# Re-assignment of the buffers that hold layer 1's second modulation weight block, with a new load order for it and for the two latent down-projection chunks

A Trainium2 kernel in raw Bass, reviewed for correctness before it was run.

## The reference

~~~python
import math
import jax, jax.numpy as jnp
from jax import lax
import numpy as np
D_MODEL = 1024
BATCH = 1
SEQ = 256
DEPTH = 2
A_HEAD_DIM = 64
A_HEADS = D_MODEL // A_HEAD_DIM
DILATED_PAIRS = ((128, 1), (512, 4), (2048, 16))
DBLK = 128
MLA_HEADS = D_MODEL // 64
Q_RANK = 3 * D_MODEL // 8
KV_RANK = D_MODEL // 4
NOPE_DIM = 64
ROPE_DIM = 32
QK_DIM = NOPE_DIM + ROPE_DIM
V_DIM = 64
QBLK = 128
ROPE_THETA = 10000.0
N_EXPERTS = 64
N_GROUPS = 8
TOPK_GROUPS = 4
TOP_K = 6
EXPERT_DIM = D_MODEL // 4
SHARED_DIM = D_MODEL // 4
ROUTED_SCALE = 2.5
EXPERT_BLOCK = 256
NORM_EPS = 1e-6
kernel_name = 'yoco_dilated_mla_moe_adaln_block'
def _layer_split():
    n_a = (DEPTH + 1) // 2
    return n_a, DEPTH - n_a
def rms_norm(x, g):
    x32 = x.astype(jnp.float32)
    y = x32 * lax.rsqrt(jnp.mean(x32 * x32, axis=-1, keepdims=True) + NORM_EPS)
    return (y * g.astype(jnp.float32)).astype(x.dtype)
def apply_rope(t, pos):
    half = t.shape[-1] // 2
    inv = jnp.power(ROPE_THETA, -jnp.arange(half, dtype=jnp.float32) / half)
    ang = pos.astype(jnp.float32)[..., None] * inv
    cos = jnp.cos(ang)[:, :, None, :]
    sin = jnp.sin(ang)[:, :, None, :]
    t1 = t[..., :half].astype(jnp.float32)
    t2 = t[..., half:].astype(jnp.float32)
    return jnp.concatenate([t1 * cos - t2 * sin, t1 * sin + t2 * cos], axis=-1).astype(t.dtype)
def alibi_slopes(n_heads):
    return jnp.exp2(-8.0 * jnp.arange(1, n_heads + 1, dtype=jnp.float32) / n_heads)
def dilated_branch(q, k, v, pos, slopes, dil, span):
    B, S, H, Dh = q.shape
    L = S // dil
    nb = -(-L // DBLK)
    Lp = nb * DBLK
    def residues(t):
        return jnp.swapaxes(t.reshape((B, L, dil) + t.shape[2:]), 1, 2)
    def pad_len(t, front, back):
        widths = [(0, 0)] * t.ndim
        widths[2] = (front, back)
        return jnp.pad(t, widths)
    def key_windows(t):
        t = pad_len(t, DBLK, Lp - L).reshape((B, dil, nb + 1, DBLK) + t.shape[3:])
        return jnp.concatenate([t[:, :, :-1], t[:, :, 1:]], axis=3)
    qb = pad_len(residues(q), 0, Lp - L).reshape(B, dil, nb, DBLK, H, Dh)
    kw = key_windows(residues(k))
    vw = key_windows(residues(v))
    pr = residues(pos)
    pq = pad_len(pr, 0, Lp - L).reshape(B, dil, nb, DBLK)
    pk = key_windows(pr)
    s = jnp.einsum('brnqhd,brnkhd->brnhqk', qb, kw,
                   preferred_element_type=jnp.float32) * (Dh ** -0.5)
    rel = (pq[..., :, None] - pk[..., None, :]).astype(jnp.float32)
    s = s - slopes[:, None, None] * rel[:, :, :, None]
    a_idx = jnp.arange(DBLK)[:, None]
    c_idx = jnp.arange(2 * DBLK)[None, :]
    dist = a_idx - c_idx + DBLK
    key_idx = jnp.arange(nb)[:, None, None] * DBLK + c_idx[None] - DBLK
    valid = (dist >= 0) & (dist <= span) & (key_idx >= 0)
    s = jnp.where(valid[:, None], s, -jnp.inf)
    m = jnp.max(s, axis=-1, keepdims=True)
    p = jnp.exp(s - m)
    l = jnp.sum(p, axis=-1)
    o = jnp.einsum('brnhqk,brnkhd->brnqhd', p.astype(v.dtype), vw,
                   preferred_element_type=jnp.float32)
    o = o / jnp.moveaxis(l, 3, 4)[..., None]
    lse = jnp.moveaxis(m[..., 0] + jnp.log(l), 3, 4)
    def back(t):
        rest = t.shape[4:]
        t = t.reshape((B, dil, Lp) + rest)[:, :, :L]
        return jnp.swapaxes(t, 1, 2).reshape((B, S) + rest)
    return back(o), back(lse)
def dilated_attention(h, pos, w_qkv, q_norm, k_norm, w_o):
    B, S, _ = h.shape
    qkv = (h @ w_qkv).reshape(B, S, 3, A_HEADS, A_HEAD_DIM)
    q = rms_norm(qkv[:, :, 0], q_norm)
    k = rms_norm(qkv[:, :, 1], k_norm)
    v = qkv[:, :, 2]
    slopes = alibi_slopes(A_HEADS)
    outs, lses = [], []
    for win, dil in DILATED_PAIRS:
        o_b, lse_b = dilated_branch(q, k, v, pos, slopes, dil, win // dil)
        outs.append(o_b)
        lses.append(lse_b)
    wts = jax.nn.softmax(jnp.stack(lses), axis=0)
    o = jnp.einsum('gbsh,gbshd->bshd', wts, jnp.stack(outs))
    return o.reshape(B, S, A_HEADS * A_HEAD_DIM).astype(h.dtype) @ w_o
def shared_kv(x, c, pos, kv_ada_w, kv_ada_b, kv_norm_g, kv_w_down, kv_latent_norm,
              kv_w_uk, kv_w_uv, kv_k_norm):
    B, S, _ = x.shape
    mod = jax.nn.silu(c) @ kv_ada_w + kv_ada_b
    shift, scale = jnp.split(mod, 2, axis=-1)
    h = rms_norm(x, kv_norm_g) * (1.0 + scale[:, None]) + shift[:, None]
    down = h @ kv_w_down
    c_kv = rms_norm(down[..., :KV_RANK], kv_latent_norm)
    k_pe = down[..., KV_RANK:]
    k_nope = (c_kv @ kv_w_uk).reshape(B, S, MLA_HEADS, NOPE_DIM)
    v = (c_kv @ kv_w_uv).reshape(B, S, MLA_HEADS, V_DIM)
    k = jnp.concatenate(
        [k_nope, jnp.broadcast_to(k_pe[:, :, None, :], (B, S, MLA_HEADS, ROPE_DIM))], axis=-1)
    k = rms_norm(k, kv_k_norm)
    k = jnp.concatenate([k[..., :NOPE_DIM], apply_rope(k[..., NOPE_DIM:], pos)], axis=-1)
    return k, v
def mla_attention(h, k, v, pos, w_dq, q_latent_norm, w_uq, q_norm, w_o):
    B, S, _ = h.shape
    c_q = rms_norm(h @ w_dq, q_latent_norm)
    q = (c_q @ w_uq).reshape(B, S, MLA_HEADS, QK_DIM)
    q = rms_norm(q, q_norm)
    q = jnp.concatenate([q[..., :NOPE_DIM], apply_rope(q[..., NOPE_DIM:], pos)], axis=-1)
    nq = S // QBLK
    qb = jnp.moveaxis(q.reshape(B, nq, QBLK, MLA_HEADS, QK_DIM), 1, 0)
    key_pos = jnp.arange(S)
    def block(args):
        qi, start = args
        s = jnp.einsum('bqhd,bkhd->bhqk', qi, k,
                       preferred_element_type=jnp.float32) * (QK_DIM ** -0.5)
        mask = (start + jnp.arange(QBLK))[:, None] >= key_pos[None, :]
        p = jax.nn.softmax(jnp.where(mask, s, -jnp.inf), axis=-1)
        return jnp.einsum('bhqk,bkhd->bqhd', p.astype(v.dtype), v)
    o = lax.map(block, (qb, jnp.arange(nq) * QBLK))
    o = jnp.moveaxis(o, 0, 1).reshape(B, S, MLA_HEADS * V_DIM)
    return o @ w_o
def swiglu(x, w_gu, w_dn):
    g, u = jnp.split(x @ w_gu, 2, axis=-1)
    return (jax.nn.silu(g) * u) @ w_dn
def routed_experts(xf, idx, wts, w_gu, w_dn):
    N, D = xf.shape
    E = w_gu.shape[0]
    K = idx.shape[1]
    A = N * K
    e = idx.reshape(-1)
    tok = jnp.repeat(jnp.arange(N, dtype=jnp.int32), K)
    w = wts.reshape(-1)
    order = jnp.argsort(e, stable=True)
    e_s, tok_s, w_s = e[order], tok[order], w[order]
    counts = jnp.bincount(e, length=E)
    padded = ((counts + EXPERT_BLOCK - 1) // EXPERT_BLOCK) * EXPERT_BLOCK
    pad_end = jnp.cumsum(padded)
    pad_start = pad_end - padded
    raw_start = jnp.cumsum(counts) - counts
    dest = pad_start[e_s] + jnp.arange(A) - raw_start[e_s]
    nblk = (A + E * (EXPERT_BLOCK - 1) + EXPERT_BLOCK - 1) // EXPERT_BLOCK
    P = nblk * EXPERT_BLOCK
    buf_tok = jnp.full((P,), N, dtype=jnp.int32).at[dest].set(tok_s)
    buf_w = jnp.zeros((P,), jnp.float32).at[dest].set(w_s.astype(jnp.float32))
    blk_e = jnp.minimum(
        jnp.searchsorted(pad_end, jnp.arange(nblk) * EXPERT_BLOCK, side='right'), E - 1)
    x_pad = jnp.concatenate([xf, jnp.zeros((1, D), xf.dtype)], axis=0)
    def step(acc, inp):
        t, wb, ei = inp
        y = swiglu(x_pad[t], w_gu[ei], w_dn[ei])
        return acc.at[t].add(y.astype(jnp.float32) * wb[:, None]), None
    acc, _ = lax.scan(step, jnp.zeros((N + 1, D), jnp.float32),
                      (buf_tok.reshape(nblk, EXPERT_BLOCK), buf_w.reshape(nblk, EXPERT_BLOCK), blk_e))
    return acc[:N].astype(xf.dtype)
def moe_ffn(h, w_router, router_bias, w_gate_up, w_down, shared_gate_up, shared_down):
    B, S, D = h.shape
    xf = h.reshape(-1, D)
    N = xf.shape[0]
    scores = jax.nn.sigmoid(jnp.einsum('nd,de->ne', xf, w_router,
                                       preferred_element_type=jnp.float32))
    sel = scores + router_bias.astype(jnp.float32)
    grp = sel.reshape(N, N_GROUPS, N_EXPERTS // N_GROUPS)
    gscore = jnp.sum(lax.top_k(grp, 2)[0], axis=-1)
    _, gidx = lax.top_k(gscore, TOPK_GROUPS)
    gmask = jnp.sum(jax.nn.one_hot(gidx, N_GROUPS), axis=1) > 0
    emask = jnp.repeat(gmask, N_EXPERTS // N_GROUPS, axis=1)
    _, idx = lax.top_k(jnp.where(emask, sel, -jnp.inf), TOP_K)
    w = jnp.take_along_axis(scores, idx, axis=1)
    w = w / jnp.sum(w, axis=-1, keepdims=True) * ROUTED_SCALE
    routed = routed_experts(xf, idx, w, w_gate_up, w_down)
    shared = swiglu(xf, shared_gate_up, shared_down)
    return (routed + shared).reshape(B, S, D)
def setup_inputs(seed: int = 0) -> dict:
    key = jax.random.key(seed)
    ks = jax.random.split(key, 40)
    ctr = [0]
    def nxt():
        ctr[0] += 1
        return ks[ctr[0] - 1]
    f32 = jnp.float32
    D = D_MODEL
    n_a, n_b = _layer_split()
    def w(shape, fan_in, scale=1.0):
        return jax.random.normal(nxt(), shape, f32) * (scale * fan_in ** -0.5)
    def gain(shape):
        return 1.0 + 0.05 * jax.random.normal(nxt(), shape, f32)
    def small(shape, s):
        return s * jax.random.normal(nxt(), shape, f32)
    x = jax.random.normal(nxt(), (BATCH, SEQ, D), f32)
    c = jax.random.normal(nxt(), (BATCH, D), f32)
    pos = (jnp.arange(SEQ, dtype=jnp.int32)[None, :]
           + jax.random.randint(nxt(), (BATCH, 1), 0, 64, dtype=jnp.int32))
    return {
        'x': x, 'c': c, 'pos': pos,
        'ada_w': w((DEPTH, D, 6 * D), D, 0.5),
        'ada_b': small((DEPTH, 6 * D), 0.05),
        'norm1_g': gain((DEPTH, D)),
        'norm2_g': gain((DEPTH, D)),
        'a_w_qkv': w((n_a, D, 3 * A_HEADS * A_HEAD_DIM), D),
        'a_q_norm': gain((n_a, A_HEAD_DIM)),
        'a_k_norm': gain((n_a, A_HEAD_DIM)),
        'a_w_o': w((n_a, A_HEADS * A_HEAD_DIM, D), A_HEADS * A_HEAD_DIM),
        'kv_ada_w': w((D, 2 * D), D, 0.5),
        'kv_ada_b': small((2 * D,), 0.05),
        'kv_norm_g': gain((D,)),
        'kv_w_down': w((D, KV_RANK + ROPE_DIM), D),
        'kv_latent_norm': gain((KV_RANK,)),
        'kv_w_uk': w((KV_RANK, MLA_HEADS * NOPE_DIM), KV_RANK),
        'kv_w_uv': w((KV_RANK, MLA_HEADS * V_DIM), KV_RANK),
        'kv_k_norm': gain((QK_DIM,)),
        'b_w_dq': w((n_b, D, Q_RANK), D),
        'b_q_latent_norm': gain((n_b, Q_RANK)),
        'b_w_uq': w((n_b, Q_RANK, MLA_HEADS * QK_DIM), Q_RANK),
        'b_q_norm': gain((n_b, QK_DIM)),
        'b_w_o': w((n_b, MLA_HEADS * V_DIM, D), MLA_HEADS * V_DIM),
        'moe_w_router': w((DEPTH, D, N_EXPERTS), D),
        'moe_router_bias': small((DEPTH, N_EXPERTS), 0.01),
        'moe_w_gate_up': w((DEPTH, N_EXPERTS, D, 2 * EXPERT_DIM), D),
        'moe_w_down': w((DEPTH, N_EXPERTS, EXPERT_DIM, D), EXPERT_DIM),
        'moe_shared_gate_up': w((DEPTH, D, 2 * SHARED_DIM), D),
        'moe_shared_down': w((DEPTH, SHARED_DIM, D), SHARED_DIM),
    }
def reference(x, c, pos, ada_w, ada_b, norm1_g, norm2_g, a_w_qkv, a_q_norm, a_k_norm, a_w_o,
              kv_ada_w, kv_ada_b, kv_norm_g, kv_w_down, kv_latent_norm, kv_w_uk, kv_w_uv,
              kv_k_norm, b_w_dq, b_q_latent_norm, b_w_uq, b_q_norm, b_w_o, moe_w_router,
              moe_router_bias, moe_w_gate_up, moe_w_down, moe_shared_gate_up, moe_shared_down):
    n_a, _ = _layer_split()
    cond = jax.nn.silu(c)
    k_sh = None
    v_sh = None
    for l in range(DEPTH):
        mod = cond @ ada_w[l] + ada_b[l]
        sh1, sc1, g1, sh2, sc2, g2 = [m[:, None, :] for m in jnp.split(mod, 6, axis=-1)]
        if l == n_a:
            k_sh, v_sh = shared_kv(x, c, pos, kv_ada_w, kv_ada_b, kv_norm_g, kv_w_down,
                                   kv_latent_norm, kv_w_uk, kv_w_uv, kv_k_norm)
        h = rms_norm(x, norm1_g[l]) * (1.0 + sc1) + sh1
        if l < n_a:
            y = dilated_attention(h, pos, a_w_qkv[l], a_q_norm[l], a_k_norm[l], a_w_o[l])
        else:
            j = l - n_a
            y = mla_attention(h, k_sh, v_sh, pos, b_w_dq[j], b_q_latent_norm[j], b_w_uq[j],
                              b_q_norm[j], b_w_o[j])
        x = x + g1 * y
        h = rms_norm(x, norm2_g[l]) * (1.0 + sc2) + sh2
        x = x + g2 * moe_ffn(h, moe_w_router[l], moe_router_bias[l], moe_w_gate_up[l],
                             moe_w_down[l], moe_shared_gate_up[l], moe_shared_down[l])
    return x
_drawn_inputs = setup_inputs
def setup_inputs(seed=0):
    import zlib
    import numpy as np
    out = dict(_drawn_inputs(seed))
    spreads = {}
    factors = {'kv_norm_g': 4.284,
     'kv_latent_norm': 3.358,
     'kv_k_norm': 5.584,
     'b_q_latent_norm': 4.97,
     'b_q_norm': 7.57}
    for name, (base, spread) in spreads.items():
        noise = np.random.default_rng([zlib.crc32(name.encode()), seed]).standard_normal(out[name].shape)
        drawn = base * np.exp(spread * noise) if base else spread * noise
        out[name] = __import__('jax').numpy.asarray(drawn.astype(out[name].dtype))
    for name, factor in factors.items():
        out[name] = (out[name] * factor).astype(out[name].dtype)
    return out
~~~

## The kernel before

This version passed the check below.

Parts that the change does not touch are left out, as marked.

~~~python
import itertools
from contextlib import ExitStack
import numpy as np
import concourse.bass as bass
from concourse import mybir
P = 128
F32 = mybir.dt.float32
F32R = mybir.dt.float32r
I32 = mybir.dt.int32
ALU = mybir.AluOpType
ACT = mybir.ActivationFunctionType
AX_X = mybir.AxisListType.X
N = 256
NT = N // P
D = 1024
KT = D // P
H = 16
HD = 64
QR = 384
KVR = 256
ROPE = 32
QK = HD + ROPE
QW = 4 * QK
E = 64
G = 8
TOPG = 4
TOPK = 6
FE = 256
ROUTED_SCALE = 2.5
THETA = 10000.0
EPS = 1e-6
C = 64
ADA = 4 * 512
FIXED = 5
OVER = 32
ITEMS = E + OVER
MASKED = -1e30
ORDER_PS, TABT_PS, PLACES, AT_PS, OVER_PS = 1, 2, 3, 4, 5
FLAGS_SB, TABT_SB, ONEHOT_SB = 1, 2, 3
PI = float(np.float32(3.1415925))
RING = 5
CH = 2048
SC = 3 * P
PASSES, PARTS, RANK_OF = [], [], []
# ... lines 45 to 60 left out
LAST_WIDE = FIXED + 17
# ... lines 62 to 76 left out
NP = len(PASSES)
SHARED_UP, SHARED_DOWN, RESIDUAL = 4, 6, 17
WHOLE, WHOLE_FROM = 2, 5
def positions(p):
    return sorted({position for _, _, position, _ in PASSES[p]})
PASS_OF = {j: p for p in range(NP) for j in positions(p)}
# ... lines 83 to 87 left out
EARLY_UNITS = ((("dn", 2, 0), 8), (("gu", 1, 0), 9), (("gu", 0, 1), 0), (("gu", 1, 1), 1), (("gu", 2, 0), 2), (("gu", 3, 0), 3),
               (("dn", 0, 0), 10), (("dn", 1, 0), 11))
LATE_UNITS = ((("gu", 0, 0), 18), (("gu", 2, 1), 4), (("gu", 3, 1), 5), (("gu", 4, 0), 6), (("gu", 4, 1), 7))
LAST_UNITS = ((("dn", 3, 0), 12), (("dn", 4, 0), 14))
UNITS = 19
ROWS_UNIT, RING_UNIT = 18, 17
ROUTER_UNIT, HT_UNIT, SECOND_UNIT = 16, 13, 15
PAIRS = 7
AT_END = {("dn", j, 0): u for j, u in zip(range(49, 60), (12, SECOND_UNIT, 14, HT_UNIT, ROUTER_UNIT, RING_UNIT, 14, 12, SECOND_UNIT, HT_UNIT,
                                                           ROUTER_UNIT))}
SHARED = ("dn", "shared", 0)
# ... lines 99 to 113 left out
def assign_units():
    turn_of = {turn: i for i, turn in enumerate(reading_order())}
    def turn_read(item):
# ... lines 117 to 119 left out
        return turn_of[("gu", PASS_OF[j], min(half, 1)) if kind == "gu" else ("dn", PASS_OF[j])]
    unit = dict(EARLY_UNITS + LATE_UNITS + LAST_UNITS)
    users = {u: [item] for item, u in unit.items()}
    signals = {u: [item] for item, u in unit.items()}
# ... lines 124 to 143 left out
UNIT, USERS, SIGNALS, LOADS = assign_units()
CO, _at = {}, 0
for _name, _n in (("ident", P), ("ones", P), ("quarters", 4), ("strips", 1), ("eps", 1), ("halfpi", 1),
                  ("tri", P), ("logcount", SC), ("causal", SC), ("slot1", 96), ("iota", OVER), ("inv", ROPE // 2), ("row", 1),
                  ("bonus_row", E), ("bonus_col", 1), ("rank_of", E)):
    CO[_name] = (_at, _at + _n)
    _at += _n
NCONST = _at
NCONST_A = CO["tri"][0]
# ... lines 153 to 158 left out
NROWS = _at
NROWS_B = NROWS - P
def constants():
# ... lines 162 to 178 left out
    put("iota", np.arange(OVER)[None, :])
    put("inv", np.power(np.float32(THETA), -np.arange(ROPE // 2, dtype=np.float32) / (ROPE // 2))[None, :])
    put("row", q)
    put("quarters", q == 32 * np.arange(4)[None, :])
# ... lines 183 to 186 left out
def build(nc: bass.Bass, t: dict, out: bass.AP):
    with ExitStack() as ctx:
        sems = {}
        def sem(name):
            if name not in sems:
                sems[name] = ctx.enter_context(nc.semaphore(name))
            return sems[name]
        def sb(name, shape, dt=F32, scope=ctx):
            return scope.enter_context(nc.sbuf_tensor(name, shape, dt))
        bank = [ctx.enter_context(nc.psum_tensor(f"bank{i}", [P, 512], F32)) for i in range(8)]
# ... lines 197 to 211 left out
        bias_row = sb("bias_row", [P, 2, E])
        ropeg = sb("ropeg", [P, 2, ROPE])
        pos_q = sb("pos_q", [P, NT], I32)
        pos_qf = sb("pos_qf", [P, NT])
# ... lines 216 to 220 left out
        small = sb("small", [P, 64])
        sincos = sb("sincos", [P, 2, NT, ROPE // 2])
        eps_c = cst[:, CO["eps"][0]:CO["eps"][1]]
        def const(name, rows=P):
# ... lines 225 to 230 left out
        with ExitStack() as att:
# ... lines 232 to 242 left out
            with ExitStack() as first:
# ... lines 244 to 247 left out
                srs = sb("srs", [P, 8, 8], scope=first)
                ang = sb("ang", [P, 4, NT, ROPE // 2], scope=first)
            with ExitStack() as heads:
                s_sb = sb("s_sb", [P, 4, SC], scope=heads)
# ... lines 252 to 254 left out
            with ExitStack() as second:
                q_sb = sb("q_sb", [P, NT, H, QK], scope=second)
                k_sb = sb("k_sb", [P, NT, H, QK], scope=second)
                kpe = sb("kpe", [P, NT, ROPE], scope=second)
                flat_kT = kT[:, :, :].rearrange("p h n -> p (h n)")
                at = [0]
                def in_kT(*shape):
# ... lines 262 to 265 left out
                    return v.rearrange(f"p ({' '.join(names)}) -> p {' '.join(names)}", **dict(zip(names, shape)))
                lat_kv = in_kT(NT, KVR)
                lat_q = in_kT(NT, QR)
                lat_kvT = in_kT(KVR // P, N)
                lat_qT = in_kT(QR // P, N)
                rt = in_kT(4, 256)
                hs_rs = in_kT(6, NT, H)
                rope_q = in_kT(4, NT, ROPE // 2)
            def hs_row(r):
                return hs_rs[:, r, :, :].rearrange("p t h -> p (t h)")
# ... lines 276 to 324 left out
            return ps[:, :].rearrange("t (c q k) -> t c q k", c=4, k=KT)
        def rows_loads():
            loads_a, loads_b = [], []
            for name in ("ada_b", "norm1_g", "norm2_g", "kv_ada_b", "kv_norm_g", "b_q_latent_norm", "kv_latent_norm"):
                r0, r1 = VR[name]
                src = t[name]
                if len(src.shape) == 2:
                    src = src.rearrange("l (k p) -> (l k) p", p=P)
                else:
                    src = src.rearrange("(k p) -> k p", p=P)
                tile, off, to = (rows_a, 0, loads_a) if r0 < P else (rows_b, P, loads_b)
                to.append((tile[r0 - off:r1 - off, :], src))
            for name, n, reps in (("a_q_norm", HD, 2), ("a_k_norm", HD, 2), ("b_q_norm", QK, 1), ("kv_k_norm", QK, 1)):
                src = t[name] if len(t[name].shape) == 2 else t[name].rearrange("(a n) -> a n", a=1)
                r = VR[name][0] - P
                for rep in range(reps):
                    loads_b.append((rows_b[r:r + 1, rep * n:rep * n + n], src))
            return loads_a, loads_b
        ROWS_A, ROWS_B = rows_loads()
        chunks = []
        def chunk(name, src, k, n):
            chunks.append((name, src, k, n))
        def by_rows(w):
            return w.rearrange("(k p) n -> p k n", p=P)
        def ada_chunks(g, k0, k1):
            for k in range(k0, k1):
                src, j = (t["ada_w"][g // 3], g % 3) if g < 6 else (t["kv_ada_w"], 0)
                chunk(("ada", g, k), src.rearrange("(p k) n -> p k n", k=KT)[:, k:k + 1, j * ADA:(j + 1) * ADA], 1, ADA)
        ADA_IN_WO = (3, 5)
        ADA_TURN = {1: 4, 2: 5, 6: 6, 3: 7, 4: 8, 5: 9}
        AMP_TURN = {1: 5, 2: 7, 3: 8}
        SUMS_TURN = {1: 1, 2: 2, 3: 3, 4: 5, 5: 6}
        PART_SUMS = 4
        ROW_TURN = {1: 1, 2: 2, 6: 3, 3: 4, 4: 6, 5: 7}
        PART_ROW = 5
        GATES_BY = {1: 0, 2: 2, 6: 4, 4: 4, 3: 4, 5: 6}
        GATE_GROUP = (1, 2, 4, 5)
        for g in (1, 2, 6):
            ada_chunks(g, 0, KT)
        for l in range(2):
            if l == 1:
                kvd = by_rows(t["kv_w_down"])
                dq = by_rows(t["b_w_dq"][0])
                chunk(("dq", 1, 1), dq[:, KT // 2:KT, :], KT // 2, QR)
                chunk(("dq", 1, 0), dq[:, 0:KT // 2, :], KT // 2, QR)
                chunk(("uk", 1, 0), by_rows(t["kv_w_uk"]), 2, D)
                chunk(("kvd", 1, 1), kvd[:, KT // 2:KT, :], KT // 2, KVR + ROPE)
                chunk(("kvd", 1, 0), kvd[:, 0:KT // 2, :], KT // 2, KVR + ROPE)
                chunk(("uv", 1, 0), by_rows(t["kv_w_uv"]), 2, D)
            wo = by_rows(t["a_w_o"][0] if l == 0 else t["b_w_o"][0])
            sgu = by_rows(t["moe_shared_gate_up"][l])
            def wo_chunk(j):
                chunk(("wo", l, j), wo[:, :, j * 256:(j + 1) * 256], KT, 256)
            def sgu_chunk(j):
                chunk(("sgu", l, j), sgu[:, :, j * 256:(j + 1) * 256], KT, 256)
            g = ADA_IN_WO[l]
            ada_chunks(g, 0, 2)
            wo_chunk(0)
            ada_chunks(g, 2, 3)
            wo_chunk(1)
            if l == 0:
                ada_chunks(g, 3, 5)
                wo_chunk(2)
                ada_chunks(g, 5, 6)
                sgu_chunk(0)
                ada_chunks(g, 6, KT)
                sgu_chunk(1)
            else:
                ada_chunks(g, 3, 4)
                wo_chunk(2)
                ada_chunks(g, 4, KT)
                sgu_chunk(0)
                sgu_chunk(1)
        number = {c[0]: i for i, c in enumerate(chunks)}
        def ring_of(i):
            return (i + 4) % RING
        whole_at = [w.rearrange("p k n -> p (k n)") for w in w_gu_0 + w_gu_1]
        whole_at += [w_gu_x[:, :, :].rearrange("p h n -> p (h n)"), w_dn_both[:, :, :, :].rearrange("p u f d -> p (u f d)"),
                     xn_hT[:, :, :].rearrange("p h n -> p (h n)")]
        unit_at, xg = [], []
        for l in range(2):
            a, b = (ring_of(number[("sgu", l, j)]) for j in range(2))
            free = [r for r in range(RING) if r not in (a, b)]
            halves = [w[:, h * KT // 2:(h + 1) * KT // 2, :].rearrange("p k n -> p (k n)") for w in w_gu_0 + w_gu_1 for h in range(2)]
            unit_at.append(halves + [w_gu_x[:, h, :] for h in range(2)] + [w.rearrange("p f n -> p (f n)") for w in w_dn_0]
                           + [xn_hT[:, 0, :], xn_hT[:, 1, :], ring[:, a, :], ring[:, b, :],
                              gate_all[:, 0:2, :].rearrange("p a d -> p (a d)"), ring[:, free[0], :], w_gu_y[:, :]])
            xg.append([ring[:, r, :].rearrange("p (k c) -> p k c", k=KT) for r in free[1:]])
            if l == 0:
                xg_rings = free[1:]
                unit_of_ring = {free[0]: RING_UNIT, a: 14, b: SECOND_UNIT}
        ADA_4_UNIT = (13, 16, 9, 7, 11, 5, 6, 8)
        ADA_4_PE, ADA_4_ACC = 3, 4
        ada_4 = [unit_at[1][u] for u in ADA_4_UNIT]
        UQ_UNIT = (0, 1, 2, 10)
        uq_w = [unit_at[1][u][:, 0:3 * QW].rearrange("p (k n) -> p k n", k=3) for u in UQ_UNIT]
        def wait_between(eng, u):
            eng.wait_ge(sem(f"unit_in{u}"), 16 * (len(SIGNALS[u]) + 1))
        def gu_item(j, half):
            return ("gu", j, half) if ("gu", j, half) in UNIT else ("gu", j, WHOLE)
        def gu_half(l, j, half):
            item = gu_item(j, half)
            return unit_at[l][UNIT[item] + (half if item[2] == WHOLE else 0)].rearrange("p (k n) -> p k n", k=KT // 2)
        def down_of(l, item):
            return unit_at[l][UNIT[item]].rearrange("p (f n) -> p f n", f=FE // P)
        def wait_unit(eng, l, item):
            u = UNIT[item]
            eng.wait_ge(sem(f"unit_in{u}"), 16 * (l * (len(SIGNALS[u]) + (u in ADA_4_UNIT + UQ_UNIT)) + SIGNALS[u].index(item) + 1))
        def wait_read(eng, l, item):
            kind, j, half = item
            if item == SHARED:
                eng.wait_ge(sem("shared_done"), l + 1)
            elif kind == "gu":
                eng.wait_ge(sem(f"gu_done{l}"), 2 * PASS_OF[j] + 1 + min(half, 1))
            else:
                eng.wait_ge(sem(f"down_done{l}"), 2 * PASS_OF[j] + 2)
        def slot(name):
            i = number[name]
            _, _, k, n = chunks[i]
            return ring[:, ring_of(i), 0:k * n].rearrange("p (k n) -> p k n", k=k)
        def freed(eng, name):
            i = number[name]
            eng.wait_ge(sem(f"chunk_used{ring_of(i)}"), i // RING + 1)
        wo_last = xn[:, :, :].rearrange("p t d -> p (t d)").rearrange("p (k n) -> p k n", k=KT)
        squares = qT[:, 8:16, :].rearrange("p k n -> p (k n)").rearrange("p (i d) -> p i d", i=4)
        part_sums = small[:, 40:48].rearrange("p (t c) -> p t c", t=NT)
        def ring_pair(r):
            return ring[:, r:r + 2, :].rearrange("p a (k s n) -> p (a k) s n", s=2, n=N)
        def as_block(w):
            return w[:, :, :].rearrange("p a n -> p (a n)").rearrange("p (k s n) -> p k s n", s=2, n=N)
        ada_0 = [ring_pair(0), ring_pair(2), as_block(w_gu_1[1]), as_block(kT)]
        qkv_rows = [qkv_w[j // 2][:, :, :].rearrange("p k n -> p (k n)")[:, (j % 2) * CH:(j % 2 + 1) * CH]
                    .rearrange("p (k n) -> p k n", k=2) for j in range(4)]
        row_of = {g: late_row if g in ADA_IN_WO else ada_row for g in ADA_TURN}
        WO_BANK = (7, 0, 1, 4)
        def piece_sem(n):
            return (4, 16) if n == 2 else (n - 3, 32)
        QKV_BANK = (0, 1, 2, 3, 6)
        XT_BANK = (4, 5, 6, 4)
        GU_BANK = [{1: 2, 2: 4}.get(p, 5) for p in range(NP)]
# ... lines 465 to 471 left out
        def _(sp):
            def load_chunks(names):
                for name in names:
                    i = number[name]
# ... lines 476 to 514 left out
            def last_down(l, item, e, f):
# ... lines 516 to 518 left out
                sp.dma_start(down_of(l, item)[:, f:f + 1, :], dn_src[l](e)[:, f:f + 1, :])\
                  .then_inc(sem(f"unit_in{u}" if f == 0 else "last_in"), 16)
            def fixed_loads(l, items):
                for item, _ in items:
                    unit_load(l, item, item[1])
# ... lines 524 to 530 left out
            for l in range(2):
                if l == 0:
# ... lines 533 to 548 left out
                    sp.dma_start(pos_q[:, :], t["pos"].rearrange("b (t p) -> p (b t)", p=P), allow_slow_non_contiguous=True)\
                      .then_inc(sem("mask_in"), 16)
                    load_chunks(order[0:1])
                    sp.wait_ge(sem("ada_0_used"), 1)
                    load_chunks(order[1:3])
                    sp.wait_ge(sem("ada_0_used"), 2)
                    load_chunks(order[3:5])
                    sp.wait_ge(sem("qkv_ps"), 4)
                    qkv_piece(4)
                    load_chunks(order[5:9])
                    sp.wait_ge(sem("qkv_ps"), 6)
                    qkv_piece(5)
                    load_chunks(order[9:16])
                    for g in range(2):
                        gate_bias(0, g)
                    sp.wait_ge(sem("xT_ps"), 4)
                    wo_last_load(0)
                    load_chunks(order[16:21])
                    fixed_loads(0, EARLY_UNITS[0:2])
                    sp.wait_ge(sem("qkv_ps"), 8)
                    fixed_loads(0, EARLY_UNITS[2:4])
                    load_chunks(order[21:number[("wo", 0, 1)] + 1])
                    sp.wait_ge(sem("qkv_ps"), 10)
                    fixed_loads(0, EARLY_UNITS[4:6])
                    load_chunks(order[number[("ada", 3, 3)]:number[("ada", 3, 5)] + 1])
                    load_chunks([("ada", 3, 6), ("ada", 3, 7)])
                    router_load(0)
                    for n in range(2):
                        sp.dma_start(bias_row[:, n, :], t["moe_router_bias"][n:n + 1, :].broadcast_to([P, E]))\
                          .then_inc(sem("router_in"), 16)
                    sp.dma_start(ropeg[:, 0, :], t["b_q_norm"][0:1, HD:QK].broadcast_to([P, ROPE])).then_inc(sem("router_in"), 16)
                    sp.dma_start(ropeg[:, 1, :], t["kv_k_norm"].rearrange("(a n) -> a n", a=1)[:, HD:QK].broadcast_to([P, ROPE]))\
                      .then_inc(sem("router_in"), 16)
                    load_chunks([("sgu", 0, 0)])
                    sp.wait_ge(sem("qkv_ps"), 12)
                    fixed_loads(0, EARLY_UNITS[6:8])
                    load_chunks([("sgu", 0, 1)])
                    done = cut[0]
                else:
                    sp.wait_ge(sem("x_part"), 8)
                    gate_bias(1, 1)
                    fixed_loads(1, EARLY_UNITS[5:6])
                    sp.wait_ge(sem("row_sb"), PART_ROW + 1)
                    router_load(1)
                    fixed_loads(1, EARLY_UNITS[1:2])
                    load_chunks(order[done:done + 2])
                    sp.wait_ge(sem("ada_4_used"), KT - ADA_4_PE)
                    fixed_loads(1, EARLY_UNITS[0:1])
                    load_chunks(order[done + 2:done + 5])
                    done += 5
                    sp.wait_ge(sem("qk_ss"), 1)
                    wo_last_load(1)
                    for j, i in enumerate((2, 3, 4, 6)):
                        sp.wait_ge(sem("uq_ps"), j + 1)
                        fixed_loads(1, EARLY_UNITS[i:i + 1])
                    sp.wait_ge(sem("ada_sums"), SUMS_TURN[4])
                    fixed_loads(1, EARLY_UNITS[7:8])
                    load_chunks(order[done:cut[l]])
                    done = cut[l]
                sp.wait_ge(sem("x_part"), 8 * l + 4)
                if l == 0:
                    sp.wait_ge(sem("ada_sums"), SUMS_TURN[3])
                else:
                    sp.wait_ge(sem("gate_ps"), 8)
                fixed_loads(l, LATE_UNITS)
                fixed_loads(l, LAST_UNITS)
                sp.wait_ge(sem("order"), l + 1)
                for items in LOADS:
                    index = {j: sp.value_load(tab_i[0:1, j:j + 1], min_val=0, max_val=E - 1)
                             for j in sorted({j for _, j, _ in items if j != "shared"})}
                    for item in items:
                        if items is LOADS[-1] and item[0] == "dn":
                            last_down(l, item, index[item[1]], 0)
                        else:
                            unit_load(l, item, index.get(item[1]))
                    if items is LOADS[-1]:
                        for item in items:
                            if item[0] == "dn":
                                last_down(l, item, index[item[1]], 1)
                def ada_4_load(k):
                    u = ADA_4_UNIT[k]
                    wait_read(sp, 0, USERS[u][-1])
                    sp.dma_start(ada_4[k].rearrange("p (a n) -> p a n", a=1),
                                 t["ada_w"][1].rearrange("(p k) n -> p k n", k=KT)[:, k:k + 1, ADA:2 * ADA])\
                      .then_inc(sem(f"unit_in{u}"), 16)
                def unit_ring_load(name):
                    wait_read(sp, 0, USERS[unit_of_ring[ring_of(number[name])]][-1])
                    load_chunks([name])
                if l == 0:
                    for k in range(ADA_4_PE):
                        ada_4_load(k)
                    sp.wait_ge(sem("gu_done0"), 2 * (NP - 2))
                    load_chunks([("kvd", 1, 1)])
                    ada_4_load(3)
                    unit_ring_load(("kvd", 1, 0))
                    unit_ring_load(("dq", 1, 0))
                    unit_ring_load(("dq", 1, 1))
                    ada_4_load(6)
                    ada_4_load(7)
                sp.wait_ge(sem("table"), l + 1)
                sp.wait_ge(sem(f"gu_done{l}"), 2 * NP)
                sp.wait_ge(sem(f"down_done{l}"), 2 * NP)
                trips = sp.value_load(tab_i[0:1, ITEMS:ITEMS + 1], min_val=NP, max_val=NP + OVER // 2)
                with sp.If(trips > NP):
                    with sp.Fori(NP, trips) as p:
                        sp.wait_ge(sem(f"gu_done{l}"), 2 * p)
                        sp.wait_ge(sem(f"down_done{l}"), 2 * p)
                        for u in range(2):
                            e = sp.value_load(tab_i[0:1, bass.ds(2 * p + (E + u - 2 * NP), 1)], min_val=0, max_val=E - 1)
                            sp.dma_start(w_gu_0[u][:, :, :], gu_src[l](e)).then_inc(sem(f"over_in{l}"), 16)
                            sp.dma_start(w_dn_0[u], dn_src[l](e)).then_inc(sem(f"over_in{l}"), 16)
                if l == 0:
                    sp.wait_ge(sem("routed"), 4)
                    ada_4_load(4)
                    ada_4_load(5)
                    load_chunks([("uk", 1, 0)])
                    for j, u in enumerate(UQ_UNIT):
                        sp.dma_start(uq_w[j], by_rows(t["b_w_uq"][0])[:, :, j * QW:(j + 1) * QW])\
                          .then_inc(sem(f"unit_in{u}"), 16)
                    done += RING
            for half in range(2):
                c = slice(half * 512, (half + 1) * 512)
                sp.wait_ge(sem("x_part"), 13 + half)
                sp.wait_ge(sem("x_act"), 1 + half)
                sp.dma_start(out[0].rearrange("(t p) d -> p t d", p=P)[:, :, c], x[:, :, c]).then_inc(sem("stored"), 16)
            sp.wait_ge(sem("stored"), 32)
        @block.tensor
        def _(pe):
            def use(name):
                i = number[name]
                pe.wait_ge(sem(f"chunk_in{ring_of(i)}"), 16 * (i // RING + 1))
                return slot(name)
            def used(name, ins):
                ins.then_inc(sem(f"chunk_used{ring_of(number[name])}"), 1)
            def mm(o, a, b, first, last):
                return nc.tensor.matmul(o, a, b, start=first, stop=last)
            def tr(o, a, rows=P):
                return nc.tensor.transpose(o, a, const("ident")[0:rows, 0:rows])
            def fill(n, w=None, b=5):
                w = cst if w is None else w
                for _ in range(n):
                    mm(bank[b][:, 0:N], w[:, 0:P], w[:, 0:N], True, True)
            def ada_4_steps():
                for k in range(ADA_4_PE):
                    wait_between(pe, ADA_4_UNIT[k])
                    for q in range(4):
                        last = mm(bank[7][32 * q:32 * q + 1, :], csilu[:, k:k + 1], ada_4[k][:, q * 512:(q + 1) * 512],
                                  k == 0, k == ADA_4_PE - 1)
                last.then_inc(sem("ada_sums"), 1)
            def norm_transposes(n):
                if n == 2:
                    ada_4_steps()
                if n != 3:
                    fill(1)
                for j in range(4):
                    if j % 2 == 0:
                        pe.wait_ge(sem("xn_ready"), 2 * n + 1 + j // 2)
                    for kk in range(2):
                        for ti in range(NT):
                            k = 2 * j + kk
                            last = tr(bank[j][:, kk * N + ti * P:kk * N + (ti + 1) * P], xn[:, ti, k * P:(k + 1) * P])
                    last.then_inc(sem("xT_ps"), 1)
            def ada_columns(g, b=7):
# ... lines 712 to 715 left out
            def ada_sums(g):
                pe.wait_ge(sem("mod_sb"), ADA_TURN[g])
                pe.wait_ge(sem("gate_sb"), GATES_BY[g])
                if g == 4:
                    pe.wait_ge(sem("ada_4_used"), KT - ADA_4_PE)
                else:
                    freed(pe, ("ada", g, KT - 1))
# ... lines 723 to 1196 left out
            for j in range(2):
                pe.wait_ge(sem("hT_dve"), 7 + j)
                pe.wait_ge(sem("hT_act"), 3 + j)
                down_half("kvd", j, hkvT, 4, KVR + ROPE)
            pe.wait_ge(sem("row_sb"), PART_ROW + 1)
            pe.wait_ge(sem("hT_dve"), 10)
# ... lines 1203 to 1234 left out
            MT_BANK = ((0, 2), (1, 3), (0, 2), (1, 3), (0, 2), (1, 3), (4, 5), (6, 3))
# ... lines 1236 to 1258 left out
        def _(act):
            A = ["act", 0, act]
# ... lines 1261 to 1430 left out
                    if b < 4:
                        copy(qT[:, 2 * b:2 * b + 2, :].rearrange("p k n -> p (k n)"), src, scale=qk_gain[:, 0:1])\
                            .then_inc(sem("qkT_sb"), 1)
                    else:
                        copy(kT[:, 2 * b - 8:2 * b - 6, :].rearrange("p k n -> p (k n)"), src).then_inc(sem("qkT_sb"), 1)
            ada_rows(2)
            attention(0)
            norm(1, ((1, 24, hT),))
            experts(0)
            root_table(2)
            norm(2, ((4, 96, hkvT), (2, 48, hT)))
            act.wait_ge(sem("ada_sums"), PART_SUMS)
            copy(ada_row[:, :], bank[7][:, :]).then_inc(sem("row_sb"), 1)
            after(("kvd", 1, 1))
            for ti in range(NT):
                nc.scalar.activation(junk[:, 512 + ti * ROPE:512 + (ti + 1) * ROPE], bank[4 + ti][:, KVR:KVR + ROPE], ACT.Square,
                                     accum_out=small[:, 12 + ti:13 + ti])
                link(A, nc.scalar.activation(junk[:, 0:KVR], bank[4 + ti][:, 0:KVR], ACT.Square, accum_out=small[:, 8 + ti:9 + ti]))
            nc.scalar.activation(small[:, 14:16], small[:, 8:10], ACT.Sqrt, bias=eps_c, scale=1.0 / KVR)\
                .then_inc(sem("lat_rt"), 1)
            act.wait_ge(sem("latT_ps"), 1)
            for kk in range(2):
                last = copy(lat_kvT[:, kk, :], bank[0][:, kk * N:(kk + 1) * N], scale=col("kv_latent_norm", kk))
            last.then_inc(sem("latT_sb"), 1)
            after(("dq", 1, 1))
            for ti in range(NT):
                link(A, nc.scalar.activation(junk[:, 0:QR], bank[6 + ti][:, 0:QR], ACT.Square, accum_out=small[:, 10 + ti:11 + ti]))
            nc.scalar.activation(small[:, 16:18], small[:, 10:12], ACT.Sqrt, bias=eps_c, scale=1.0 / QR)\
                .then_inc(sem("lat_rt"), 1)
            act.wait_ge(sem("latT_ps"), 2)
            for kk in range(3):
                last = copy(lat_qT[:, kk, :], bank[1 + kk // 2][:, (kk % 2) * N:(kk % 2 + 1) * N],
                            scale=col("b_q_latent_norm", kk))
            last.then_inc(sem("latT_sb"), 1)
            for ti in range(NT):
                if ti == 1:
                    after(("uk", 1, 0))
                for half in range(2):
                    last = nc.scalar.activation(xn[:, ti, half * 512:(half + 1) * 512], bank[4 + 2 * ti + half][:, :], ACT.Square)
                last.then_inc(sem("qk_sq"), 1)
            def qk_root(n):
                act.wait_ge(sem("qk_ss"), n + 1)
                r = slice(0, 32) if n == 0 else slice(8 * n - 8, 8 * n)
                nc.scalar.activation(hs_row(3 if n == 0 else 2)[:, r], hs_row(1 if n == 0 else 0)[:, r], ACT.Sqrt, bias=eps_c,
                                     scale=1.0 / QK).then_inc(sem("qk_rt"), 1)
            qk_root(0)
            act.wait_ge(sem("ada_4_used"), 3)
            for j in range(4):
                act.wait_ge(sem("uq_ps"), j + 1)
                heads = slice(4 * j, 4 * j + 4)
                for ti in range(NT):
                    copy(q_sb[:, ti, heads, :], bank[2 * (j % 2) + ti][:, 0:QW].rearrange("p (h d) -> p h d", d=QK))\
                        .then_inc(sem("up_act"), 1)
                if j:
                    qk_root(j)
                act.wait_ge(sem("up_act"), 2 * j + 2)
                nc.scalar.activation(junk[:, 0:2 * QW].rearrange("p (t h d) -> p t h d", t=NT, d=QK), q_sb[:, :, heads, :],
                                     ACT.Square).then_inc(sem("qk_sq"), 1)
            qk_root(4)
            after(("uv", 1, 0))
            for ti in range(NT):
                copy(v_sb[:, ti, 512:1024], bank[4 + 2 * ti + 1][:, :]).then_inc(sem("up_act"), 1)
            for g in range(8):
                act.wait_ge(sem("mT_ps"), 2 * g + 1)
                copy(qT[0:QK, 2 * g:2 * g + 2, :].rearrange("p k n -> p (k n)"), bank[(0, 1, 0, 1, 0, 1, 4, 6)[g]][0:QK, :], scale=qk_gain[0:QK, 1:2])\
                    .then_inc(sem("mT_act"), 1)
            attention(1)
            norm(3, ((3, 72, hT),))
            experts(1)
        @block.vector
        def _(dve):
            V = ["dve", 0, dve]
            v = nc.vector
            def after(name):
                freed(dve, name)
            def flat(a):
                return a.rearrange("p a b -> p (a b)")
            v.memset(gate_all[:, 0, 0:N], 0.0).then_inc(sem("bank_zero"), 1)
            v.memset(bank[7][:, :], 0.0).then_inc(sem("bank_zero"), 1)
            def modulation(g, a=None, s0=None, gain=None, b=7):
                bias = col("kv_ada_b", 0, 16) if g == 6 else col("ada_b", 16 * g, 16)
                dve.wait_ge(sem("ada_ps"), ADA_TURN[g] + 1)
                v.tensor_tensor(mod[:, 16 * g:16 * g + 16], bank[b][:, 0:16], bias, ALU.add).then_inc(sem("mod_sb"), 1)
                dve.wait_ge(sem("mod_sb"), ADA_TURN[g] + 1)
                if a is not None:
                    v.scalar_tensor_tensor(out=amp[:, a, :], in0=mod[:, s0:s0 + 8], scalar=1.0, in1=gain, op0=ALU.add,
                                           op1=ALU.mult).then_inc(sem("amp"), 1)
            def gate_half(n, half, b=7):
                dve.wait_ge(sem("gate_in"), 16 * min(2 * (n // 2 + 1), 3))
                dve.wait_ge(sem("gate_ps"), 2 * n + half + 1)
                gh = gate[:, n % 2, half * 512:(half + 1) * 512]
                v.tensor_tensor(gh, bank[b][:, :], gh, ALU.add).then_inc(sem("gate_sb"), 1)
            def ada_step(g, k):
# ... lines 1524 to 1535 left out
            def ada_4_step(k):
                wait_between(dve, ADA_4_UNIT[k])
                acc_4, w = ada_4[ADA_4_ACC], ada_4[k]
                if k == ADA_4_PE:
# ... lines 1540 to 1543 left out
                else:
                    ins = v.scalar_tensor_tensor(out=acc_4, in0=w, scalar=csilu[:, k:k + 1], in1=acc_4, op0=ALU.mult, op1=ALU.add)
                ins.then_inc(sem("ada_4_used"), 1)
                dve.wait_ge(sem("ada_4_used"), k + 1 - ADA_4_PE)
            def norm_scale(n):
                if n:
# ... lines 1550 to 1854 left out
            BY_DVE = {c: chunks_1_2[c + 1:c + 2] for c in range(4)}
# ... lines 1856 to 1905 left out
            ada_4_step(4)
            after(("kvd", 1, 1))
            dve.wait_ge(sem("lat_rt"), 1)
            for ti in range(NT):
                v.tensor_copy(kpe[:, ti, :], bank[4 + ti][:, KVR:KVR + ROPE])
            def latent_norm(n, lat, s0, b, width):
                dve.wait_ge(sem("lat_rt"), n + 1)
# ... lines 1913 to 1915 left out
                last.then_inc(sem("lat_n"), 1)
            latent_norm(0, lat_kv, 14, 4, KVR)
            ada_4_step(5)
            dve.wait_ge(sem("sines"), 1)
            sin, cos = sincos[:, 0, :, :], sincos[:, 1, :, :]
            half_r = ROPE // 2
            gain_q = ropeg[:, 0, :].rearrange("p (a r) -> p a r", a=2)
            for n, (f, a) in enumerate(((cos, 0), (sin, 1), (sin, 0), (cos, 1))):
                last = v.tensor_tensor(rope_q[:, n, :, :], f, gain_q[:, a:a + 1, :].broadcast_to([P, NT, half_r]), ALU.mult)
            link(V, last)
            def rotate(a, b, fs, shape):
# ... lines 1927 to 1934 left out
                link(V, v.tensor_tensor(b, r[2], r[3], ALU.add))
            link(V, v.tensor_tensor(kpe[:, :, :], kpe[:, :, :], ropeg[:, 1:2, :].broadcast_to([P, NT, ROPE]), ALU.mult))
            rotate(kpe[:, :, 0:half_r], kpe[:, :, half_r:ROPE], (cos, sin, sin, cos), [P, NT, half_r])
            ada_4_step(6)
            after(("dq", 1, 1))
# ... lines 1940 to 1955 left out
            def k_norm():
                dve.wait_ge(sem("qk_rt"), 1)
                link(V, v.reciprocal(hs_row(5), hs_row(3)))
                for ti in range(NT):
                    for half in range(2):
                        hs = slice(8 * half, 8 * half + 8)
                        v.tensor_tensor(k_sb[:, ti, hs, 0:HD], bank[4 + 2 * ti + half][:, :].rearrange("p (h d) -> p h d", d=HD),
                                        hs_rs[:, 5, ti, hs].unsqueeze(2).broadcast_to([P, 8, HD]), ALU.mult)
                    last = v.tensor_tensor(k_sb[:, ti, :, HD:QK], kpe[:, ti:ti + 1, :].broadcast_to([P, H, ROPE]),
                                           hs_rs[:, 5, ti, :].unsqueeze(2).broadcast_to([P, H, ROPE]), ALU.mult)
                last.then_inc(sem("qk_norm"), 1)
            for j in range(4):
# ... lines 1968 to 1999 left out
_INS = ["x", "c", "pos", "ada_w", "ada_b", "norm1_g", "norm2_g", "a_w_qkv", "a_q_norm", "a_k_norm", "a_w_o", "kv_ada_w",
# ... lines 2001 to 2003 left out
def kernel(**inputs):
# ... lines 2005 to 2008 left out
    for name in _INS + ["consts"]:
        a = np.ascontiguousarray(constants() if name == "consts" else inputs[name])
        arrays[f"in_{name}"] = a
        tensors[name] = nc.dram_tensor(f"in_{name}", a.shape, mybir.dt.from_np(a.dtype), kind="ExternalInput").ap()
    out = nc.dram_tensor("out", (1, N, D), F32, kind="ExternalOutput").ap()
# ... lines 2014 to 2017 left out
~~~

## The change

At the end of layer 0's experts, the sync queue prefetches layer 1's weights into ring slots and expert-weight units as they fall free. The change lets more of the eight slices of modulation block 4 load before the overflow loop, so that only the slice in a unit the overflow loop rewrites waits for `routed`. The accumulator of the vector engine's part moves to another unit, and the two early expert loads of layer 1 swap places to match. The two `kvd` halves also swap ring slots, so that the half the tensor engine uses first arrives first.

~~~diff
--- before.py
+++ after.py
@@ -367,10 +367,10 @@
                 dq = by_rows(t["b_w_dq"][0])
                 chunk(("dq", 1, 1), dq[:, KT // 2:KT, :], KT // 2, QR)
                 chunk(("dq", 1, 0), dq[:, 0:KT // 2, :], KT // 2, QR)
                 chunk(("uk", 1, 0), by_rows(t["kv_w_uk"]), 2, D)
+                chunk(("kvd", 1, 0), kvd[:, 0:KT // 2, :], KT // 2, KVR + ROPE)
                 chunk(("kvd", 1, 1), kvd[:, KT // 2:KT, :], KT // 2, KVR + ROPE)
-                chunk(("kvd", 1, 0), kvd[:, 0:KT // 2, :], KT // 2, KVR + ROPE)
                 chunk(("uv", 1, 0), by_rows(t["kv_w_uv"]), 2, D)
             wo = by_rows(t["a_w_o"][0] if l == 0 else t["b_w_o"][0])
             sgu = by_rows(t["moe_shared_gate_up"][l])
             def wo_chunk(j):
@@ -412,9 +412,9 @@
             xg.append([ring[:, r, :].rearrange("p (k c) -> p k c", k=KT) for r in free[1:]])
             if l == 0:
                 xg_rings = free[1:]
                 unit_of_ring = {free[0]: RING_UNIT, a: 14, b: SECOND_UNIT}
-        ADA_4_UNIT = (13, 16, 9, 7, 11, 5, 6, 8)
+        ADA_4_UNIT = (13, 16, 9, 7, 8, 6, 5, 11)
         ADA_4_PE, ADA_4_ACC = 3, 4
         ada_4 = [unit_at[1][u] for u in ADA_4_UNIT]
         UQ_UNIT = (0, 1, 2, 10)
         uq_w = [unit_at[1][u][:, 0:3 * QW].rearrange("p (k n) -> p k n", k=3) for u in UQ_UNIT]
@@ -592,18 +592,18 @@
                     router_load(1)
                     fixed_loads(1, EARLY_UNITS[1:2])
                     load_chunks(order[done:done + 2])
                     sp.wait_ge(sem("ada_4_used"), KT - ADA_4_PE)
-                    fixed_loads(1, EARLY_UNITS[0:1])
+                    fixed_loads(1, EARLY_UNITS[7:8])
                     load_chunks(order[done + 2:done + 5])
                     done += 5
                     sp.wait_ge(sem("qk_ss"), 1)
                     wo_last_load(1)
                     for j, i in enumerate((2, 3, 4, 6)):
                         sp.wait_ge(sem("uq_ps"), j + 1)
                         fixed_loads(1, EARLY_UNITS[i:i + 1])
                     sp.wait_ge(sem("ada_sums"), SUMS_TURN[4])
-                    fixed_loads(1, EARLY_UNITS[7:8])
+                    fixed_loads(1, EARLY_UNITS[0:1])
                     load_chunks(order[done:cut[l]])
                     done = cut[l]
                 sp.wait_ge(sem("x_part"), 8 * l + 4)
                 if l == 0:
@@ -637,15 +637,15 @@
                 if l == 0:
                     for k in range(ADA_4_PE):
                         ada_4_load(k)
                     sp.wait_ge(sem("gu_done0"), 2 * (NP - 2))
-                    load_chunks([("kvd", 1, 1)])
+                    load_chunks([("kvd", 1, 0)])
+                    unit_ring_load(("kvd", 1, 1))
                     ada_4_load(3)
-                    unit_ring_load(("kvd", 1, 0))
                     unit_ring_load(("dq", 1, 0))
                     unit_ring_load(("dq", 1, 1))
-                    ada_4_load(6)
-                    ada_4_load(7)
+                    for k in range(4, 7):
+                        ada_4_load(k)
                 sp.wait_ge(sem("table"), l + 1)
                 sp.wait_ge(sem(f"gu_done{l}"), 2 * NP)
                 sp.wait_ge(sem(f"down_done{l}"), 2 * NP)
                 trips = sp.value_load(tab_i[0:1, ITEMS:ITEMS + 1], min_val=NP, max_val=NP + OVER // 2)
@@ -658,11 +658,10 @@
                             sp.dma_start(w_gu_0[u][:, :, :], gu_src[l](e)).then_inc(sem(f"over_in{l}"), 16)
                             sp.dma_start(w_dn_0[u], dn_src[l](e)).then_inc(sem(f"over_in{l}"), 16)
                 if l == 0:
                     sp.wait_ge(sem("routed"), 4)
-                    ada_4_load(4)
-                    ada_4_load(5)
                     load_chunks([("uk", 1, 0)])
+                    ada_4_load(7)
                     for j, u in enumerate(UQ_UNIT):
                         sp.dma_start(uq_w[j], by_rows(t["b_w_uq"][0])[:, :, j * QW:(j + 1) * QW])\
                           .then_inc(sem(f"unit_in{u}"), 16)
                     done += RING
@@ -1473,9 +1472,9 @@
                 r = slice(0, 32) if n == 0 else slice(8 * n - 8, 8 * n)
                 nc.scalar.activation(hs_row(3 if n == 0 else 2)[:, r], hs_row(1 if n == 0 else 0)[:, r], ACT.Sqrt, bias=eps_c,
                                      scale=1.0 / QK).then_inc(sem("qk_rt"), 1)
             qk_root(0)
-            act.wait_ge(sem("ada_4_used"), 3)
+            act.wait_ge(sem("ada_4_used"), 4)
             for j in range(4):
                 act.wait_ge(sem("uq_ps"), j + 1)
                 heads = slice(4 * j, 4 * j + 4)
                 for ti in range(NT):
~~~

## The check

The check is the build for the chip, then a run in the instruction-level simulator with its race detector on. The run must end, and the outputs must be finite and agree with the reference within bounds. The ways it can end:

A. it passes
B. a data race: two accesses to the same memory (SBUF, PSUM or DRAM) that nothing orders, a PSUM bank conflict among them
C. a semaphore race: a wait that different increments can meet, or an increment or clear that is not ordered with a wait and can change what the wait sees
D. deadlock or hang: instructions wait on each other for ever, whether the build finds the cycle, the simulator stops, or the run times out
E. NaN or inf turns up in an output or on the way
F. wrong values: finite, but they differ from the reference by more than the check allows
G. a read of memory that was never written or still holds another tile's data, or an access out of bounds
H. the build refuses the kernel: no space, an operand or instruction that the hardware rules do not allow, or a check of the builder such as low-precision accumulation
I. the chip stops the program with an error

## The review, before the run

**Units that hold slices of block 4 (the riskiest part).** `ADA_4_UNIT` goes from (13,16,9,7,11,5,6,8) to (13,16,9,7,8,6,5,11). The set is unchanged, so the `u in ADA_4_UNIT + UQ_UNIT` term in `wait_unit` and the counts in `wait_between` keep their values for every unit. Slice k still goes with `csilu[:, k:k + 1]`, so the sum and its order are the same.

**Overflow loop.** It rewrites `w_gu_0[u]` (units 0 to 3) and `w_dn_0[u]` (units 10 and 11). Unit 11 is now slice 7, and its load comes after `sp.wait_ge(sem("routed"), 4)`. Slices 4 to 6 use units 8, 6 and 5, which the loop's visible DMAs do not touch. Units 8 and 6 were already loaded at this point before.

**Unit 5, loaded earlier.** It used to load after `routed`; now only `wait_read(sp, 0, USERS[u][-1])` guards it. Unit 5 is the upper half of `w_gu_1[0]`, so a WHOLE item may cover it while signalling on unit 4. `USERS` is kept apart from `SIGNALS`, and the odd units 13, 9 and 7 already relied on the same guard before the overflow loop. All layer 0 loads are issued by then, so that wait cannot block for ever. Hidden overflow scratch laid over unit 5 is the one thing the visible lines do not exclude.

**Accumulator.** `acc_4 = ada_4[ADA_4_ACC]` moves from unit 11 to unit 8 and lives until `ada_sums(4)`.
- `EARLY_UNITS[0:1]` (unit 8) now waits for `ada_sums` at `SUMS_TURN[4]` = 5.
- `EARLY_UNITS[7:8]` (unit 11) waits for `ada_4_used` ≥ 5, when slice 7 has been read.
- Nothing else can lie over either unit there: unit 11 held the accumulator until `ada_sums(4)` before, and unit 8 already received its layer 1 expert weights at `ada_4_used` ≥ 5.

**Scalar engine's wait, 3 to 4.** Steps 3 to 7 raise `ada_4_used` to 1 through 5. The old value 3 covered units 7, 11 and 5; the new value 4 covers 7, 8, 6 and 5. If `q_sb` lies over unit 5, the fourth step is the right one. It is reachable: `ada_4_step(6)` comes in DVE order before the `dq` work that leads to `qk_ss`, and ACT has already waited for that in `qk_root(0)`. Scalar writes ahead of this wait either were already ordered before the old read of unit 5 (those up to `lat_rt` 1), or were already unordered with it, or follow `latT_ps` 2, which the vector engine should feed after step 6.

**Vector writes.** `kpe` is written between steps 4 and 5 while units 5 and 6 are pending, as before. `k_norm` comes after both.

**Ring slots.** Layer 0 uses chunks 0 to 36, so dq11=37, dq10=38, uk=39, kvd(1,0)=40, kvd(1,1)=41. With `(i + 4) % RING` they land in rings 1, 2, 3, 4, 0. sgu 33 and 36 are in rings 2 and 0, so `unit_of_ring` has keys 1, 2 and 0. `unit_ring_load(("kvd", 1, 1))` finds ring 0 and waits for unit 15's last reader. `("kvd", 1, 0)` takes ring 4 behind the same `2 * (NP - 2)` wait that guarded that ring before.

**Ring counts.** Both chunks are the ninth on their ring: `use` waits for 144, and `freed` for `chunk_used0` ≥ 9. The tensor engine runs j=0 then j=1, so `after(("kvd", 1, 1))` still names the last half. The five chunks covered by `done += RING` are each loaded once, and 45 and 46 reuse rings 4 and 0 in release order.

**Deadlock.** The reordered waits in SP all depend on work whose inputs were issued earlier. Layer 1's moved loads sit behind waits that already stood in the same places.

**Shapes, PSUM, numerics.** Every unit in the list is read as 2048 columns as before; banks and arithmetic are unchanged.

Least trust: the earlier load into unit 5, together with hidden aliases of `w_gu_1[0]`.

A 84%, B 7%, C 2%, D 3%, E 0.5%, F 2%, G 1%, H 0.3%, I 0.2%.
Forecast: A.

## The result

The version passed the check. It also gave the right result on a Trainium2 chip.

## An earlier try

An earlier version of this change read memory that it had not written, or went out of bounds:

~~~text
RuntimeError: Attempt to read data for sbuf tensor w_gu_11 (id: 91) accessed memory that's potentially conflicting with
  - q_sb (line 195, 
~~~

From that version to this one:

~~~diff
--- before.py
+++ after.py
@@ -407,19 +407,19 @@
             free = [r for r in range(RING) if r not in (a, b)]
             halves = [w[:, h * KT // 2:(h + 1) * KT // 2, :].rearrange("p k n -> p (k n)") for w in w_gu_0 + w_gu_1 for h in range(2)]
             unit_at.append(halves + [w_gu_x[:, h, :] for h in range(2)] + [w.rearrange("p f n -> p (f n)") for w in w_dn_0]
                            + [xn_hT[:, 0, :], xn_hT[:, 1, :], ring[:, a, :], ring[:, b, :],
                               gate_all[:, 0:2, :].rearrange("p a d -> p (a d)"), ring[:, free[0], :], w_gu_y[:, :]])
             xg.append([ring[:, r, :].rearrange("p (k c) -> p k c", k=KT) for r in free[1:]])
             if l == 0:
                 xg_rings = free[1:]
                 unit_of_ring = {free[0]: RING_UNIT, a: 14, b: SECOND_UNIT}
-        ADA_4_UNIT = (13, 16, 9, 7, 6, 5, 8, 11)
+        ADA_4_UNIT = (13, 16, 9, 7, 8, 6, 5, 11)
         ADA_4_PE, ADA_4_ACC = 3, 4
         ada_4 = [unit_at[1][u] for u in ADA_4_UNIT]
         UQ_UNIT = (0, 1, 2, 10)
         uq_w = [unit_at[1][u][:, 0:3 * QW].rearrange("p (k n) -> p k n", k=3) for u in UQ_UNIT]
         def wait_between(eng, u):
             eng.wait_ge(sem(f"unit_in{u}"), 16 * (len(SIGNALS[u]) + 1))
         def gu_item(j, half):
             return ("gu", j, half) if ("gu", j, half) in UNIT else ("gu", j, WHOLE)
         def gu_half(l, j, half):
@@ -587,28 +587,28 @@
                 else:
                     sp.wait_ge(sem("x_part"), 8)
                     gate_bias(1, 1)
                     fixed_loads(1, EARLY_UNITS[5:6])
                     sp.wait_ge(sem("row_sb"), PART_ROW + 1)
                     router_load(1)
                     fixed_loads(1, EARLY_UNITS[1:2])
                     load_chunks(order[done:done + 2])
                     sp.wait_ge(sem("ada_4_used"), KT - ADA_4_PE)
-                    fixed_loads(1, EARLY_UNITS[0:1])
+                    fixed_loads(1, EARLY_UNITS[7:8])
                     load_chunks(order[done + 2:done + 5])
                     done += 5
                     sp.wait_ge(sem("qk_ss"), 1)
                     wo_last_load(1)
                     for j, i in enumerate((2, 3, 4, 6)):
                         sp.wait_ge(sem("uq_ps"), j + 1)
                         fixed_loads(1, EARLY_UNITS[i:i + 1])
                     sp.wait_ge(sem("ada_sums"), SUMS_TURN[4])
-                    fixed_loads(1, EARLY_UNITS[7:8])
+                    fixed_loads(1, EARLY_UNITS[0:1])
                     load_chunks(order[done:cut[l]])
                     done = cut[l]
                 sp.wait_ge(sem("x_part"), 8 * l + 4)
                 if l == 0:
                     sp.wait_ge(sem("ada_sums"), SUMS_TURN[3])
                 else:
                     sp.wait_ge(sem("gate_ps"), 8)
                 fixed_loads(l, LATE_UNITS)
                 fixed_loads(l, LAST_UNITS)
@@ -1467,19 +1467,19 @@
                 for half in range(2):
                     last = nc.scalar.activation(xn[:, ti, half * 512:(half + 1) * 512], bank[4 + 2 * ti + half][:, :], ACT.Square)
                 last.then_inc(sem("qk_sq"), 1)
             def qk_root(n):
                 act.wait_ge(sem("qk_ss"), n + 1)
                 r = slice(0, 32) if n == 0 else slice(8 * n - 8, 8 * n)
                 nc.scalar.activation(hs_row(3 if n == 0 else 2)[:, r], hs_row(1 if n == 0 else 0)[:, r], ACT.Sqrt, bias=eps_c,
                                      scale=1.0 / QK).then_inc(sem("qk_rt"), 1)
             qk_root(0)
-            act.wait_ge(sem("ada_4_used"), 3)
+            act.wait_ge(sem("ada_4_used"), 4)
             for j in range(4):
                 act.wait_ge(sem("uq_ps"), j + 1)
                 heads = slice(4 * j, 4 * j + 4)
                 for ti in range(NT):
                     copy(q_sb[:, ti, heads, :], bank[2 * (j % 2) + ti][:, 0:QW].rearrange("p (h d) -> p h d", d=QK))\
                         .then_inc(sem("up_act"), 1)
                 if j:
                     qk_root(j)
                 act.wait_ge(sem("up_act"), 2 * j + 2)
~~~

## Which parts matter

Each of these was run through the same check:

- the change without its part at lines 416 to 416 (from `ADA_4_UNIT = (13, 16, 9, 7, 11, 5, 6, 8)`) of the kernel before: failed with a data race ("RaceCondition: Single-core race (core 0) / READ(w_dn_0) without proper synchronization with prior op WRITE(w_dn_0) that updates unit_in11 to 144, but this READ only waited on unit_in11 >= 128. The prior op is SDMA packets on HWDGE queue of SP (qSPDynamicHW) engines 0,1,2,3,4,5,6,7,8,9,10,11,12,13,14,15 (#250 on engine 0). / Prior Instruction I-1701 :  SP DMACopy wait:S[ada_4_used]>=5 out=[dt.float32@w_dn_0_set+2048:[[4096, 128], [1, 2048]]] in=[dt.float32@in_moe_w_down_set+17039360:[[2048, 128], [1, 2048]]] queue=qSPDynamicHW mode=Copy oob_is_err=True cc")
- the change without its part at lines 662 to 1477 (from `ada_4_load(4)`) of the kernel before: failed with a data race ("RaceCondition: Single-core race (core 0) / WRITE(w_gu_x) without proper synchronization with prior op WRITE(w_gu_x) that updates unit_in8 to 192, but this WRITE only waited on unit_in8 >= 176. Both are SDMA packets (numbered per (queue, engine) ring, over the whole run, in the order their producers registered them): prior is packets on HWDGE queue of SP (qSPDynamicHW) engines 0,1,2,3,4,5,6,7,8,9,10,11,12,13,14,15 (#235 on engine 0); current is packets on HWDGE queue of SP (qSPDynamicHW) engines 0,1,2,3,4,5,6,7,8,9,10,11,12,13,14,15 (#238 on engine 0): sa")

## Why

**Accumulator.** `acc_4 = ada_4[ADA_4_ACC]` with `ADA_4_PE, ADA_4_ACC = 3, 4`, so the unit at index 4 of the table outlives the others: it is used until `ada_sums(4)` has read it on the tensor engine. It needs two protections.

The first is against layer 1's expert loads. Unit 8 is refilled by `EARLY_UNITS[0:1]`, now behind `sp.wait_ge(sem("ada_sums"), SUMS_TURN[4])`. Unit 11, now only slice 7, is refilled by `EARLY_UNITS[7:8]` at `KT - ADA_4_PE` = 5, when its one read is over. The run with the old table but the new load places shows the slip. The accumulator stayed in unit 11, and the load with `wait:S[ada_4_used]>=5` wrote `w_dn_0_set+2048` against a READ ordered only by `unit_in11 >= 128`. The message does not name the reader. The vector steps are over at 5, so it fits `ada_sums(4)`.

The second is against tensors laid over the same memory. The earlier try had the accumulator in unit 6. That unit is half of `w_gu_1[1]`, which matches the refused tensor `w_gu_11`, in conflict with `q_sb`. ACT's wait before it writes `q_sb` asked for three steps, while the accumulator was needed until `ada_sums(4)`. Unit 8 lies in `w_gu_x`. The version before the change already filled it with layer 1 weights at `ada_4_used` ≥ 5, while `q_sb` was in use, so `q_sb` cannot lie there.

**ACT's wait.** Steps 3 to 6 raise `ada_4_used` to 1 to 4 and use units 7, 8, 6 and 5. `act.wait_ge(sem("ada_4_used"), 4)` therefore covers every slice in `w_gu_1`. At 3, unit 5 would have only an indirect order: step 6 stands before the `dq` work in the vector engine's code, and ACT waits for `qk_ss` in `qk_root(0)`. The value 3 was not run alone, so whether 4 is needed is not settled.

**One load per slice.** The loads are 0 to 2, then 3, then `range(4, 7)`, then 7 after `routed`: each once. The run that kept the old `ada_4_load(4)` and `ada_4_load(5)` loaded unit 8 twice. The numbers #235 and #238 fit slice 4, slices 5 and 6, then slice 4 again. That run reverted ACT's wait as well, but the race it reported is the double load.

**Overflow loop.** It writes `w_gu_0` and `w_dn_0`, that is units 0 to 3, 10 and 11. Only unit 11 of the table is among them, and `ada_4_load(7)` follows `sp.wait_ge(sem("routed"), 4)`. Slices 4 to 6 use units 8, 6 and 5. Loading unit 11 before the loop would expose it to the loop's writes. The run with the old table did load it there, as slice 4, but the race it reported is the later one above, so no run shows the loop's write. #235 and #238 leave room only for slices 5 and 6 between them, if the numbers count DMAs. On this input the loop then issued no load, and its ordering rests on the code.

**Ring slots.** With `(i + 4) % RING`, `("kvd", 1, 0)` is chunk 40 in ring 4 and `("kvd", 1, 1)` is chunk 41 in ring 0. `unit_of_ring` has keys 1, 2 and 0, so only the second may go through `unit_ring_load`. Swapping the chunks without swapping the two load calls would look up key 4, which is missing (not run). No run isolates this part, and none measures the time gained.

## On a chip

This version gave the right result on a Trainium2 chip, but neither pass shows the order against the overflow loop if the input took no overflow trip, as the DMA numbers suggest. The Trainium skill's page "DMA: Bandwidth & Descriptors" says that two DMAs in flight on one semaphore can satisfy a wait before the first has fully landed, so loading a unit once between its waits matters on the chip too.

## The review in hindsight

The forecast was right. The deciding step was the accumulator paragraph: it gave the accumulator a life until `ada_sums(4)`, matched each early load to its new wait, and used the version before the change to show that nothing else lies over unit 8. The first part-run and the earlier try both failed in exactly that area.

One real weakness is the placing of least trust on "the earlier load into unit 5". The runs show that which unit holds the accumulator was a fragile choice; no run isolates the load into unit 5.

`q_sb` was also named only in "If `q_sb` lies over unit 5". The tool's message on the earlier try names `w_gu_11`, the tensor of units 6 and 7. `LATE_UNITS` places units 4 to 7 behind `x_part` and `gate_ps`, while unit 8 is filled early. That contrast separates units that may lie under attention tensors from one that cannot, and would have made the argument firmer.

## What to carry to other kernels

When a table that maps work to buffers is permuted, find the entry with the longest life first, and check both every refill of its buffer and every tensor laid over it. In the first part-run a refill gated on the slices' reads raced with a read that fits the accumulator's; in the earlier try a tensor laid over the accumulator was written too soon. Then count the loads of each entry: keeping an old load call beside a new loop loaded one unit twice and was caught as a race.
